# Decoder stack with attention, convolution, recurrent heads and product-key expert layer

A Trainium2 kernel in Tile, and a series of changes to it. Each change is traced through the code, then its result is given.

The kernel runs 256 tokens of width 1024 through several layers in one unrolled program, as two token tiles of 128 partitions. `Stream` loads packed weights in plan order into `raw` tiles and splits each half into a rounded `wh` and a remainder `wl`, so that `mm3` builds a product from three matmuls into PSUM. Activations pass between layers as transposed pairs from `new_xT`, which alternates between `xpa` and `xp`, and as row-major tiles such as `h4` and `mixed`. The last layer picks product-key experts, adds the first tile's gates into the DRAM tile `gd` by accumulating scatters, and builds the second tile's gates on chip. Tile orders engines and DMAs through the tiles they touch, gives out slots at the first write, and in this kernel drops ordering only where `declare_no_dep` says so.

## The inputs

The reference program's inputs, by name, type and shape:

~~~text
x: float32 [1, 256, 1024]
attn_w_qkv: float32 [1, 1024, 3072]
attn_w_o: float32 [1, 1024, 1024]
attn_lambda_q1: float32 [1, 64]
attn_lambda_k1: float32 [1, 64]
attn_lambda_q2: float32 [1, 64]
attn_lambda_k2: float32 [1, 64]
attn_subln_g: float32 [1, 128]
conv_w_in: float32 [1, 1024, 3072]
conv_w: float32 [1, 3, 1024]
conv_w_out: float32 [1, 1024, 1024]
ffn_w_gate: float32 [2, 1024, 2816]
ffn_w_up: float32 [2, 1024, 2816]
ffn_w_down: float32 [2, 2816, 1024]
ln1_g: float32 [2, 1024]
ln1_b: float32 [2, 1024]
ln2_g: float32 [2, 1024]
ln2_b: float32 [2, 1024]
mem_2: float32 [1, 256, 1024]
mix_norm_g_2: float32 [1, 1024]
w_in_2: float32 [1, 1024, 3592]
conv_w_2: float32 [1, 4, 1024]
conv_b_2: float32 [1, 1024]
igate_b_2: float32 [1, 4]
fgate_b_2: float32 [1, 4]
mlstm_norm_g_2: float32 [1, 512]
sb_norm_g_2: float32 [1, 512]
w_out_2: float32 [1, 1024, 1024]
xattn_norm_g_2: float32 [1, 1024]
mem_norm_g_2: float32 [1, 1024]
xattn_wq_2: float32 [1, 1024, 1024]
xattn_wkv_2: float32 [1, 1024, 2048]
xattn_wo_2: float32 [1, 1024, 1024]
ffn_norm_g_2: float32 [1, 1024]
peer_wq_2: float32 [1, 1024, 2048]
peer_subkeys_2: float32 [1, 8, 2, 128, 128]
peer_u_2: float32 [1, 16384, 1024]
peer_v_2: float32 [1, 16384, 1024]
final_norm_g_2: float32 [1024]
~~~

## The kernel

This version passes the check below. Parts that the changes do not touch are left out, as marked.

~~~python
import math
from contextlib import ExitStack
import numpy as np
import concourse.bass as bass
import concourse.tile as tile
from concourse import mybir
from concourse._compat import with_exitstack
F32 = mybir.dt.float32
I32 = mybir.dt.int32
F32R = mybir.dt.float32r
BF = mybir.dt.bfloat16
U32 = mybir.dt.uint32
AF = mybir.ActivationFunctionType
OP = mybir.AluOpType
AX = mybir.AxisListType
PSUM = bass.MemoryType.PSUM
S = 256
D = 1024
KT = 8
DFF = 2816
NFT = DFF // 128
CW = 2048
HW = 1024
ALPHA = 4.0 ** 0.25
LAM_INIT = 0.8 - 0.6 * math.exp(-0.3 * 0)
NEG = -1.0e30
NE = 128
NZ = 32
CRED0, CRED1 = 2.0, 1.3
HOT0 = 91
def stat_pack(w):
    k, f = w.shape
    a = w.reshape(k // 128, 128, f // 128, 128).transpose(2, 1, 0, 3)
    return a.reshape(f // 128, 128, (k // 128) * 128)
def pair(a, b):
    return np.concatenate([a, b], axis=1)
def mov_pack(w):
    k, n = w.shape
    a = w.reshape(k // 128, 128, n // 512, 512).transpose(2, 1, 0, 3)
    a = a.reshape(n // 512, 128, (k * 4) // CW, CW).transpose(0, 2, 1, 3)
    return [a[i, j] for i in range(a.shape[0]) for j in range(a.shape[1])]
def down_pack(w):
    k, n = w.shape
    a = w.reshape(k // 256, 2, 128, n).transpose(0, 2, 1, 3).reshape(k // 256, 128, 2 * n)
    return [a[i] for i in range(k // 256)]
# ... lines 46 to 72 left out
def plan_back():
    return [("pq", i) for i in range(8)] + [("u", i) for i in range(NE // 2)] + [("v", i) for i in range(NE // 2)]
def prep(inp):
    g = {k: np.asarray(v) for k, v in inp.items()}
    ch = {}
    def put(name, lst):
        for i, a in enumerate(lst):
            ch[(name, i)] = a
# ... lines 81 to 110 left out
    A = {}
# ... lines 112 to 138 left out
def consts():
# ... lines 140 to 144 left out
    C = np.ones((128, S), f)
# ... lines 146 to 160 left out
    iota = np.tile(i.astype(f)[None], (128, 1))
# ... lines 162 to 164 left out
CST = {"ident": (0, 128), "iota": (128, 128), "tok": (256, 2)}
# ... lines 166 to 168 left out
NCST = NC0 + 128 * 7
class Stream:
    def __init__(self, nc, plan, src, raw, pools, nfront, rb, hb, look):
        self.nc, self.plan, self.src = nc, plan, src
        self.raw, self.pools, self.nfront, self.rb, self.hb, self.look = raw, pools, nfront, rb, hb, look
# ... lines 174 to 178 left out
    def dma(self, n):
        while self.nd < min(n, len(self.plan)):
            t = self.raw.tile([128, CW], F32, name="raw", bufs=self.rb)
# ... lines 182 to 190 left out
    def parts(self, n):
        return [slice(0, 512), slice(512, HW)] if n == 0 else [slice(0, HW)]
    def pre(self, n):
        while self.np < min(n, 2 * len(self.plan)):
# ... lines 195 to 197 left out
            h = sp.tile([128, HW], F32R, name="wh", bufs=self.hb)
            for s in self.parts(self.np):
                self.nc.scalar.activation(h[:, s], self.R[i][:, k * HW:(k + 1) * HW][:, s], AF.Copy)
            self.T[self.np] = (h, sp.tile([128, HW], F32R, name="wl", bufs=self.hb))
            self.np += 1
    def split(self, n):
        while self.ns < min(n, 2 * len(self.plan)):
            self.pre(self.ns + 1)
            while self.mid:
                self.mid.pop(0)()
            i, k = divmod(self.ns, 2)
            h, l = self.T[self.ns]
            for s in self.parts(self.ns):
                self.sub[k].tensor_tensor(l[:, s], self.R[i][:, k * HW:(k + 1) * HW][:, s], h.bitcast(F32)[:, s],
                                             op=OP.subtract)
            self.ns += 1
            if k == 1:
                del self.R[i]
                self.dma(i + 1 + self.rb)
    def get(self, key):
        assert self.plan[self.i] == key, (self.plan[self.i], key)
        i = self.i
        self.i += 1
        def half(k):
            n = 2 * i + k
            self.split(n + 1 + self.look)
            return self.T[n]
        return half
@with_exitstack
def body(ctx, tc, I, O):
    nc = tc.nc
    V, A, P, G = nc.vector, nc.scalar, nc.tensor, nc.gpsimd
    ctx.enter_context(tc.manual_schedule())
    cpool = ctx.enter_context(tc.tile_pool(name="cpool", bufs=1))
    rpool = ctx.enter_context(tc.tile_pool(name="rpool", bufs=2))
    xpa = ctx.enter_context(tc.tile_pool(name="xpa", bufs=1))
    small = ctx.enter_context(tc.tile_pool(name="small", bufs=4))
    dp = ctx.enter_context(tc.tile_pool(name="dp", bufs=1, space=bass.MemoryType.DRAM))
    mm = ctx.enter_context(tc.tile_pool(name="mm", bufs=4, space=PSUM))
    accp = ctx.enter_context(tc.tile_pool(name="accp", bufs=1, space=PSUM))
    def bank():
        return mm.tile([128, 512], F32, name="mm")
    def sm(shape, dt=F32, name="sm", bufs=None):
        return small.tile(shape, dt, name=name, **({} if bufs is None else dict(bufs=bufs)))
    fctx = ExitStack()
    sp2 = ctx.enter_context(tc.tile_pool(name="sp2", bufs=3))
    cst = cpool.tile([128, NC0], F32, name="cst")
    fcp = fctx.enter_context(tc.tile_pool(name="fcp", bufs=1))
    cst2 = fcp.tile([128, NCST - NC0], F32, name="cst2")
    ident = cst[:, 0:128]
    def C(n):
        a, w = CST[n]
        return cst[:, a:a + w] if a < NC0 else cst2[:, a - NC0:a - NC0 + w]
    lamt = fcp.tile([128, 256], F32, name="lamt")
    cols = cpool.tile([128, 65], F32, name="cols")
    gs = cpool.tile([128, 1], F32, name="gs")
    nlam = cpool.tile([128, 1], F32, name="nlam")
    nhalf = cpool.tile([128, 8], F32, name="nhalf")
    def vec(i, pool=None):
        t = (pool or fp).tile([128, D], F32, name="gb", bufs=3)
        G.dma_start(t, I["vec"][i:i + 1, :].to_broadcast([128, D]))
        return t
    def set_exp_ln():
        A.add_instruction(mybir.InstLoadActFuncSet(name=nc.get_next_instruction_name(), act_func_set_id=6,
                                                   engine=mybir.EngineType.Activation, ins=[], outs=[]))
    def inv_sqrt(a, n, name):
        r = sm([128, n], name=name, bufs=1)
        A.activation(r, a, AF.Ln)
        A.activation(r, r, AF.Exp, scale=-0.5)
        u = sm([128, n], name=name + "u", bufs=1)
        V.tensor_tensor(u, a, r, op=OP.mult)
        V.scalar_tensor_tensor(u, u, -0.5, r, op0=OP.mult, op1=OP.mult)
        V.scalar_tensor_tensor(r, u, 1.5, r, op0=OP.add, op1=OP.mult)
        return r
    def inv_sqrt_pool(a, n, name):
        r = sm([128, n], name=name)
        G.tensor_tensor(r, a, nhalf[:, :n], op=OP.pow)
        return r
    def rsq(v, eps, scale, n, name="rs", f=inv_sqrt_pool):
        a = sm([128, n], name=name + "a", bufs=1 if n >= 8 else None)
        V.tensor_scalar(a, v, scale, eps, op0=OP.mult, op1=OP.add)
        return f(a, n, name)
    def mm3(ps, lh, ll, rh, rl, first, last):
        P.matmul(ps, lh, rh, start=first, stop=False)
        P.matmul(ps, lh, rl, start=False, stop=False)
        P.matmul(ps, ll, rh, start=False, stop=last)
    FRESH = {}
# ... lines 285 to 298 left out
    def proj_mov(pss, w, x, k0):
        for k in range(2):
            wk = w(k)
            for j in range(2):
                kt = k0 + 2 * k + j
                a = j * 512
                for t in range(2):
                    mm3(pss[t], x[0][:, kt, t * 128:t * 128 + 128], x[1][:, kt, t * 128:t * 128 + 128],
                        wk[0][:, a:a + 512], wk[1][:, a:a + 512], kt == 0, kt == KT - 1)
    def split_to(h, l, src):
        A.activation(h, src, AF.Copy)
        V.tensor_tensor(l, src, h.bitcast(F32), op=OP.subtract)
    def to_T(src, t, x, later=False):
        todo = []
        for hf in range(2):
# ... lines 314 to 321 left out
        def low():
            for h, l, p3 in todo:
                V.tensor_tensor(l, p3, h.bitcast(F32), op=OP.subtract)
# ... lines 325 to 328 left out
    def new_xT():
        xslot[0] ^= 1
        p = (xpa, xp)[xslot[0]]
        xh = p.tile([128, KT, S], F32R, name=f"xTh{xslot[0]}")
        xl = p.tile([128, KT, S], F32R, name=f"xTl{xslot[0]}")
        return xh, xl
    def acc_banks():
        return [[accp.tile([128, 512], F32, name=f"acc{t}{nb}") for nb in range(2)] for t in range(2)]
    def down_mm(acc, x, kt, t, w, j, first, last):
        wj = w(j)
        for nb in range(2):
            a = nb * 512
            mm3(acc[t][nb], x[0][:, kt, t * 128:t * 128 + 128], x[1][:, kt, t * 128:t * 128 + 128],
                wj[0][:, a:a + 512], wj[1][:, a:a + 512], first, last)
    LNS = {}
    OFF = (0, 1)
    junk = cpool.tile([128, D], BF, name="junk")
    def ln_a(t, nb, acc, h):
        if nb == 0:
            LNS[t] = (wp.tile([128, D], F32, name="r"), sm([128, 12], name="st"))
        r, st = LNS[t]
        s = slice(nb * 512, nb * 512 + 512)
        V.scalar_tensor_tensor(r[:, s], h[:, t, s], ALPHA, acc[t][nb], op0=OP.mult, op1=OP.add)
        V.bn_stats(st[:, nb * 6:nb * 6 + 6], r[:, s])
    def ln_b(t, hn, gb, bb):
# ... lines 354 to 360 left out
        for i, s in enumerate(hv):
# ... lines 362 to 364 left out
            else:
                V.scalar_tensor_tensor(hn[:, t, s], r[:, s], rs, bb[:, s], op0=OP.mult, op1=OP.add)
    def rms_rstd(src, f=inv_sqrt_pool):
        ss = sm([128, 1], name="ss")
        A.activation(junk, src, AF.Square, accum_out=ss)
        return rsq(ss, 1e-6, 1.0 / D, 1, "rs1", f)
    def ss_half(src, nb, key):
        if nb == 0:
            LNS[key] = sm([128, 2], name="ssh")
        A.activation(junk[:, :512], src, AF.Square, accum_out=LNS[key][:, nb:nb + 1])
    def rms_b(src, key, gb):
        ss = LNS.pop(key)
        a = sm([128, 2], name="ssa")
        V.tensor_scalar(a[:, 0:1], ss[:, 0:1], 1.0 / D, 1e-6, op0=OP.mult, op1=OP.add)
        V.scalar_tensor_tensor(a[:, 1:2], ss[:, 1:2], 1.0 / D, a[:, 0:1], op0=OP.mult, op1=OP.add)
        rs = inv_sqrt_pool(a[:, 1:2], 1, "rs1")
        if "hg" in LNS:
            r = LNS.pop("hg")
            V.tensor_scalar(r[:, 0:512], r[:, 0:512], rs, None, op0=OP.mult)
            A.activation(r[:, 512:], r[:, 512:], AF.Copy, scale=rs)
            return r
        r = wp.tile([128, D], F32, name="r")
        for s in (slice(0, 512), slice(512, 1024)):
            V.scalar_tensor_tensor(r[:, s], src[:, s], rs, gb[:, s], op0=OP.mult, op1=OP.mult)
        return r
    def add_a(t, nb, acc, h, hn, gb):
# ... lines 391 to 393 left out
        if t == 1:
            if nb == 0:
                LNS["hg"] = wp.tile([128, D], F32, name="r")
# ... lines 397 to 431 left out
    def finish(acc, items, fa, fb, x, *rest, **kw):
        finish_any(acc, items, fa, fb, x, *rest, **kw)
        FRESH[id(x[0])] = x[0]
    def finish_any(acc, items, fa, fb, x, fa0=(), fb0=(), two=False, early=0, first=2, warm=0):
        if fb0 and not two:
            W.sub = [V, G]
# ... lines 438 to 477 left out
    sp = fctx.enter_context(tc.tile_pool(name="sp", bufs=3))
    hp = fctx.enter_context(tc.tile_pool(name="hp", bufs=2))
    fp = fctx.enter_context(tc.tile_pool(name="fp", bufs=1))
    xp = fctx.enter_context(tc.tile_pool(name="xp", bufs=1))
    wp = fctx.enter_context(tc.tile_pool(name="wp", bufs=2))
    kvp = fctx.enter_context(tc.tile_pool(name="kvp", bufs=1))
    mctx = ExitStack()
    mtp = mctx.enter_context(tc.tile_pool(name="mtp", bufs=1))
    front, back = plan_front(), plan_back()
    def src(i):
        if i < len(front):
            return I["ws"][i]
        n, c = back[i - len(front)]
        return I[{"pq": "pq", "u": "us", "v": "vs"}[n]][c]
    W = Stream(nc, front + back, src, rpool, (sp2, sp), len(front), 2, 3, 2)
    h0 = hp.tile([128, 2, D], F32, name="h")
    xT = new_xT()
    xraw = kvp.tile([128, KT, S], F32, name="kmT")
    xsrc = I["xT"].rearrange("p (a b) -> p a b", a=KT)
    lctx = ExitStack()
    lp = lctx.enter_context(tc.tile_pool(name="lp", bufs=2))
    rope = lp.tile([128, 512], F32, name="rope", bufs=1)
    mem_in = [wp.tile([128, D], F32, name="r") for t in range(2)]
    g_mem = fp.tile([128, D], F32, name="gb", bufs=3)
# ... lines 502 to 510 left out
    def x_load(a, b, e=nc.sync):
        e.dma_start(xraw[:, a:b, :], xsrc[:, a:b, :])
    def x_split(a, b):
        split_to(xT[0][:, a:b, :], xT[1][:, a:b, :], xraw[:, a:b, :])
# ... lines 515 to 524 left out
    v0 = kvp.tile([128, 2, D], F32, name="vm")
# ... lines 526 to 544 left out
    mTh = mtp.tile([128, KT, S], F32R, name="mTh")
    mTl = mtp.tile([128, KT, S], F32R, name="mTl")
    mT = (mTh, mTl)
    kmT = kvp.tile([128, KT, S], F32, name="kmT")
    ROT = [(q + 8) % 16 if q < 16 else q for q in range(32)]
    QK, SC, AT, ON = {}, {}, {}, {}
    def abank(name, ok):
        return accp.tile([128, 512], F32, name=name) if ok else bank()
    def qk_proj(h):
# ... lines 554 to 557 left out
        raw = lp.tile([128, 512], F32, name="qkraw")
        A.activation(raw, ps, AF.Copy)
        QK[h] = raw
    def qk_rot(h):
        raw = QK.pop(h)
        sw = lp.tile([128, 512], F32, name="qksw")
# ... lines 564 to 566 left out
        qk = lp.tile([128, 512], F32, name="qk")
# ... lines 568 to 571 left out
    def scores(h):
        qk = QK.pop(h)
        pc = [abank(f"acc1{c}", h < 6) for c in range(2)]
        at = lp.tile([128, 384], F32, name="at")
# ... lines 576 to 587 left out
        pe = lp.tile([128, 2, 384], F32, name="pe")
# ... lines 589 to 606 left out
    def pv_a(h):
# ... lines 608 to 611 left out
        aT = lp.tile([128, 384], F32, name="aT")
        A.activation(aT, ps[:, :384], AF.Copy)
        AT[h] = aT
    def pv_b(h):
# ... lines 616 to 622 left out
        on = lp.tile([128, 256], F32, name="on")
# ... lines 624 to 627 left out
    def pv_n(h):
        po, on, r = ON.pop(h)
        for t in range(2):
            ts = slice(t * 128, t * 128 + 128)
            V.tensor_scalar(on[:, ts], po[:, ts], r[:, t:t + 1], None, op0=OP.mult)
        ON[h] = on
# ... lines 634 to 644 left out
    def w_o(acc, x, name, i, ts=(0, 1)):
        if (name, i) not in wo:
            wo[name, i] = W.get((name, i))
        w = wo[name, i]
        for j in range(2):
            for t in ts:
                kt = 2 * i + j
                down_mm(acc, x, kt, t, w, j, kt == 0, kt == KT - 1)
    MK = {}
    def mem_k0(i):
        MK[i] = w, ps = (W.get(("mk", i)), bank())
        proj_stat(ps[:, :256], w, 0, mT)
    def mem_k1(i):
        w, ps = MK.pop(i)
        proj_stat(ps[:, 256:], w, 1, mT)
        A.activation(kmT[:, 2 * i:2 * i + 2, :], ps.rearrange("p (a b) -> p a b", a=2), AF.Copy)
    vm = kvp.tile([128, 2, D], F32, name="vm")
    VM = {}
    def mem_v(i):
        nb, hf = divmod(i, 2)
        if hf == 0:
            VM[nb] = [bank(), bank()]
        w = W.get(("mv", i))
        proj_mov(VM[nb], w, mT, hf * 4)
        if hf == 1:
            for t in range(2):
                A.activation(vm[:, t, nb * 512:nb * 512 + 512], VM[nb][t], AF.Copy)
    def mem_norm(t):
        r = mem_in[t]
        rs = rms_rstd(r)
        V.scalar_tensor_tensor(r, r, rs, g_mem, op0=OP.mult, op1=OP.mult)
# ... lines 676 to 718 left out
    def ln_boundary(acc, items, h, gi, fa0, fb0, early=0):
        hn = hp.tile([128, 2, D], F32, name="h")
        x = new_xT()
        gb, bb = vec(gi), vec(gi + 1)
        def fb(t):
            ln_b(t, hn, gb, bb)
            return hn[:, t, :]
        finish(acc, items, lambda t, nb: ln_a(t, nb, acc, h), fb, x, fa0, fb0, early=early)
        return hn, x
    def o_items(x, name, i0):
        r = []
        for i in range(i0, 4):
            w = W.get((name, i))
            r += [(x, 2 * i + j, w, j) for j in range(2)]
        return r
    f2ctx = ExitStack()
    wif = kvp.tile([128, 64], F32, name="wif")
    wih = kvp.tile([128, 64], F32R, name="wih")
    wil = kvp.tile([128, 64], F32R, name="wil")
    identb = kvp.tile([128, 128], BF, name="identb")
    mskb = kvp.tile([128, 128], BF, name="mskb")
    bif = kvp.tile([8, 1], F32, name="bif")
    nc.sync.dma_start(wif, I["wif"])
    nc.sync.dma_start(bif, I["bif"])
    h1, xT = ln_boundary(acc, o_items(oT, "wo0", 3), h0, 0, [lambda: mem_k0(1)], [lambda: mem_k1(1)], early=0)
    lctx.close()
    fp2 = f2ctx.enter_context(tc.tile_pool(name="fp2", bufs=2))
    gd = dp.tile([128 * NE * 128, 1], F32, name="gd")
    gz = gd.rearrange("(a p f) o -> a p (f o)", a=NZ, p=128)
    zt = fp2.tile([128, 256], F32, name="zt", bufs=1)
    V.memset(zt, 0.0)
    zn = [0]
    def zero():
        if True:
            n = gz.shape[2]
            nc.sync.dma_start(gz[zn[0]].rearrange("p (a b) -> p a b", b=256), zt[:, None, :].to_broadcast([128, n // 256, 256]))
            zn[0] += 1
    z0 = front.index(("gu0", 1))+2
    for z in range(NZ):
        W.after.setdefault(z0 + z * 6 // 8, []).append(zero)
    def ffn(i, x):
        acc = acc_banks()
        HT = {}
        wd = {}
        def gu(f):
# ... lines 764 to 767 left out
            s = fp2.tile([128, 256], F32, name="sil")
            A.activation(s, pg[:, :256], AF.Silu)
            V.tensor_tensor(s, s, pg[:, 256:], op=OP.mult)
            if f % 2 == 0:
                HT[f // 2] = (fp2.tile([128, 2, S], F32R, name="hTh", bufs=3),
                              fp2.tile([128, 2, S], F32R, name="hTl", bufs=3))
# ... lines 774 to 801 left out
    def conv_ew(c):
        pb, px = cps.pop(c)
        cs = fp2.tile([128, 256], F32, name="cs")
        A.activation(cs, pb[:, 256:], AF.Copy)
        u = fp2.tile([128, 258], F32, name="cu")
        V.memset(u[:, 0:2], 0.0)
        V.tensor_tensor(u[:, 2:], cs, px[:, :256], op=OP.mult)
        y = fp2.tile([128, 256], F32, name="cy")
# ... lines 810 to 814 left out
    for i in range(12):
        w = W.get(("cv", i))
        for k in range(2):
            c, j = cseq[2 * i + k]
            if j == 0:
                cps[c] = (bank(), bank())
            ps = cps[c][0][:, :256] if j == 0 else cps[c][0][:, 256:] if j == 1 else cps[c][1][:, :256]
            proj_stat(ps, w, k, xT)
            if j == 2:
                conv_ew(c)
    w_o(acc, cT, "cvo", 0)
    w_o(acc, cT, "cvo", 1)
    W.split(2 * W.i + 4)
    h3, xT = ln_boundary(acc, o_items(cT, "cvo", 2), h2, 4, [lambda: mem_k0(3)], [lambda: mem_k1(3)], early=0)
    acc, items = ffn(1, xT)
    h4 = hp.tile([128, 2, D], F32, name="h")
    gb, bb, gm = vec(6), vec(7), vec(8)
    xT = new_xT()
    def ln_rms(t):
        ln_b(t, h4, gb, bb)
        def rest():
            for nb in range(2):
                ss_half(h4[:, t, nb * 512:nb * 512 + 512], nb, ("ss", t))
            return rms_b(h4[:, t, :], ("ss", t), gm)
        return rest
    finish(acc, items, lambda t, nb: ln_a(t, nb, acc, h3), ln_rms, xT, [lambda: mem_v(0)], [lambda: mem_v(1)], True, early=0)
    f2ctx.close()
    mTo, mT = mT, new_xT()
    for k in range(2):
        G.dma_start(mT[k], mTo[k])
    mctx.close()
    xctx = ExitStack()
    mp = xctx.enter_context(tc.tile_pool(name="mp", bufs=2))
    KS = 128.0 ** -0.5
    gmx = vec(13)
    vx = mp.tile([128, 2, 4, 130], F32, name="vx", bufs=1)
    sgo = mp.tile([128, 2, 512], F32, name="sgo", bufs=1)
    vs = mp.tile([128, 2, 512], F32, name="vs", bufs=1)
    set_exp_ln()
    pg = bank()
    for i, j in ((0, 0), (1, 0), (0, 1)):
        for kt in range(KT):
            P.matmul(pg[0:8, :256], (wih, wil)[i][:, kt * 8:kt * 8 + 8], xT[j][:, kt, :], start=i + j + kt == 0,
                     stop=j == 1 and kt == KT - 1)
    FRESH.clear()
    zT = wp.tile([128, D], F32, name="r")[0:8, 0:256]
# ... lines 861 to 890 left out
    Rm = mp.tile([128, 4, 2, 128], F32, name="Rm", bufs=1)
    MX = sm([128, 3, 4], name="MX", bufs=1)
# ... lines 893 to 919 left out
    QKM, MQ = {}, {}
    def mqk(h, k):
        if k == 0:
            MQ[h] = (W.get(("mqk", h)), bank())
        w, ps = MQ[h]
        proj_stat(ps[:, k * 256:k * 256 + 256], w, k, xT)
        if k == 0:
            return
        del MQ[h]
        pad = wp.tile([128, D], F32, name="r")[:, 0:520].rearrange("p (a b) -> p a b", a=2)
        G.memset(pad[:, :, 0:3], 0.0)
        A.activation(pad[:, :, 3:259], ps.rearrange("p (a b) -> p a b", a=2), AF.Copy)
        y = QKM[h] = mp.tile([128, 2, 256], F32, name="qkm", bufs=4)
        for a in range(2):
            ft = a * 4 + h
            V.tensor_scalar(y[:, a, :], pad[:, a, 0:256], cols[:, 24 + 4 * ft:25 + 4 * ft], cols[:, 56 + ft:57 + ft],
                            op0=OP.mult, op1=OP.add)
            for j in range(1, 4):
                V.scalar_tensor_tensor(y[:, a, :], pad[:, a, j:j + 256], cols[:, 24 + 4 * ft + j:25 + 4 * ft + j],
                                       y[:, a, :], op0=OP.mult, op1=OP.add)
        mq_act.append(lambda: A.activation(y, y, AF.Silu))
    mq_act = []
    mixed = hp.tile([128, 2, D], F32, name="h")
    M1, M2 = {}, {}
    def ml_1(h):
        qk = QKM[h]
        ps = bank()
        for t in range(2):
            ts = slice(t * 128, t * 128 + 128)
            P.matmul(ps[:, ts], qk[:, 0, ts], qk[:, 1, ts], start=True, stop=True)
        P.transpose(ps[:, 256:384], qk[:, 1, 0:128], ident)
        pp = mp.tile([128, 256], F32, name="pp")
        V.scalar_tensor_tensor(pp, ps[:, :256], KS, Rm[:, h].rearrange("p a b -> p (a b)"), op0=OP.mult, op1=OP.mult)
        kw = mp.tile([128, 128], F32, name="kw")
        V.tensor_scalar(kw, ps[:, 256:384], ws[:, h:h + 1], None, op0=OP.mult)
        M1[h] = (pp, kw)
    def ml_2(h):
# ... lines 957 to 962 left out
        pt = mp.tile([128, 256], F32, name="pt")
        A.activation(pt, ps[:, :256], AF.Copy)
        cx = mp.tile([128, 130], F32, name="cx")
        V.tensor_copy(cx, ps[:, 256:386])
        M2[h] = (pt, cx)
    def ml_3(h):
# ... lines 969 to 973 left out
        xs = mp.tile([128, 130], F32, name="xs")
        A.activation(xs, ps[:, 260:390], AF.Copy, scale=ex[:, 2, h:h + 1])
        n1 = mp.tile([128, 130], F32, name="n1")
        V.tensor_tensor(n1, xs, ps[:, 130:260], op=OP.add)
        for t in range(2):
            num = ps[:, 0:130] if t == 0 else n1
            dn = sm([128, 1], name="dn")
            V.tensor_scalar(dn, num[:, 128:129], -1.0, ex[:, t, h:h + 1], op0=OP.mult, op1=OP.max)
            V.tensor_tensor(dn, dn, num[:, 128:129], op=OP.max)
            rc = sm([128, 1], name="rcd")
            V.reciprocal(rc, dn)
            hs = slice(h * 128, h * 128 + 128)
            V.scalar_tensor_tensor(mixed[:, t, hs], num[:, 0:128], rc, sgo[:, t, hs], op0=OP.mult, op1=OP.mult)
    def ml_ss():
        ss = sm([128, 8], name="ss8", bufs=1)
        for t in range(2):
            sq = wp.tile([128, D], F32, name="r")[:, 0:512]
            A.activation(sq, mixed[:, t, 0:512], AF.Square)
            G.tensor_tensor(mixed[:, t, 0:512], mixed[:, t, 0:512], gmx[:, 0:512], op=OP.mult)
            V.tensor_reduce(ss[:, 4 * t:4 * t + 4], sq.rearrange("p (a b) -> p a b", a=4), axis=AX.X, op=OP.add)
        V.tensor_scalar(ss, ss, 1.0 / 128, 1e-6, op0=OP.mult, op1=OP.add)
        return ss
    def ml_norm(ss):
        rs = inv_sqrt(ss, 8, "rs8")
        for t in (1, 0):
            for h in range(4):
                hs = slice(h * 128, h * 128 + 128)
                V.tensor_scalar(mixed[:, t, hs], mixed[:, t, hs], rs[:, 4 * t + h:4 * t + h + 1], None, op0=OP.mult)
    SZ, SA, SQ = {}, {}, {}
    def sq_proj(i, k):
        if k == 0:
            SQ[i] = (W.get(("sqk", i)), bank(), mp.tile([128, 512], F32, name="qks"))
        w, ps, q = SQ[i]
        proj_stat(ps[:, k * 256:k * 256 + 256], w, k, xT)
        if k == 0:
            A.activation(q[:, :256], ps[:, :256], AF.Copy, scale=0.125)
        else:
            V.tensor_copy(q[:, 256:], ps[:, 256:])
    def sb_z(i):
        q = SQ.pop(i)[2]
        zz = [accp.tile([128, 512], F32, name=f"acc{i % 2}{e}") if i < 3 else bank() for e in range(2)]
        for e in range(2):
            cp = slice(e * 64, e * 64 + 64)
            P.matmul(zz[e][:, 0:256], q[cp, 256:384], q[cp, 0:256], start=True, stop=False, skip_group_check=True)
        for e in range(2):
            cp = slice(e * 64, e * 64 + 64)
            P.matmul(zz[e][:, 256:384], q[cp, 384:512], q[cp, 128:256], start=False, stop=False,
                     skip_group_check=True)
        for e in range(2):
            az = mp.tile([128, 384], F32, name="az", bufs=3)
            A.activation(az, zz[e][:, :384], AF.Abs)
            A.activation(az, az, AF.Exp, scale=-1.0)
            A.activation(az, az, AF.Ln, bias=1.0)
            sv = mp.tile([128, 512], F32, name="spv")
            V.scalar_tensor_tensor(sv[:, :384], zz[e][:, :384], 0.0, az, op0=OP.max, op1=OP.add)
            s3 = sv.rearrange("p (a b) -> p a b", a=2)[:, :, 0:128]
            V.tensor_tensor(s3, s3, C("strict")[:, None, :].to_broadcast([128, 2, 128]), op=OP.mult)
            SZ[2 * i + e] = (zz[e], sv)
    def sb_c(h):
        z, sv = SZ[h]
        kw = dict(start=False, stop=False, skip_group_check=True)
        P.matmul(z[:, 0:256], C("ntrev"), sv[:, 0:256], **kw)
        P.matmul(z[:, 128:256], C("nones"), sv[:, 256:384], **kw)
        P.matmul(z[:, 256:384], C("ntrev"), sv[:, 256:384], **kw)
        P.matmul(z[:, 0:128], identb, mskb, **kw)
        P.matmul(z[:, 256:384], identb, mskb, start=False, stop=True, skip_group_check=True)
        aa = mp.tile([128, 384], F32, name="az", bufs=3)
        A.activation(aa, z[:, :384], AF.Exp)
        SA[h] = aa
    def sb_v(h):
        aa = SA.pop(h)
        z = SZ.pop(h)[0]
        hs = slice(h * 64, h * 64 + 64)
        P.matmul(z[:, 384:448], aa[:, 0:128], vs[:, 0, hs], start=True, stop=True)
        P.matmul(z[:, 448:512], aa[:, 128:256], vs[:, 0, hs], start=True, stop=False)
        P.matmul(z[:, 448:512], aa[:, 256:384], vs[:, 1, hs], start=False, stop=True)
        A.activation(mixed[:, :, 512 + h * 64:576 + h * 64], z[:, 384:512].rearrange("p (a b) -> p a b", a=2), AF.Copy)
    def sb_norm():
        ss = sm([128, 16], name="ss16", bufs=1)
        for t in range(2):
            sq = wp.tile([128, D], F32, name="r")[:, 0:512]
            A.activation(sq, mixed[:, t, 512:], AF.Square)
            G.tensor_tensor(mixed[:, t, 512:], mixed[:, t, 512:], gmx[:, 512:], op=OP.mult)
            V.tensor_reduce(ss[:, 8 * t:8 * t + 8], sq.rearrange("p (a b) -> p a b", a=8), axis=AX.X, op=OP.add)
        rs = rsq(ss, 1e-6, 1.0 / 64, 16, "rs16", inv_sqrt)
        for t in range(2):
            o = mixed[:, t, 512:]
            o3 = o.rearrange("p (a b) -> p a b", a=8)
            V.tensor_tensor(o3, o3, rs[:, 8 * t:8 * t + 8, None].to_broadcast([128, 8, 64]), op=OP.mult)
    def to_T_half(src, t, x, hf):
        ps = bank()
        for q in range(4):
            kt = hf * 4 + q
            P.transpose(ps[:, q * 128:q * 128 + 128], src[:, kt * 128:kt * 128 + 128], ident)
        p3 = ps.rearrange("p (a b) -> p a b", a=4)
        split_to(x[0][:, hf * 4:hf * 4 + 4, t * 128:t * 128 + 128], x[1][:, hf * 4:hf * 4 + 4, t * 128:t * 128 + 128], p3)
    for t in range(2):
        A.activation(vx[:, t, :, 0:128], pss[t].rearrange("p (a b) -> p a b", a=4), AF.Copy)
    W.sub = [G, V]
    for h in range(4):
        mqk(h, 0)
        if h == 0:
            for i in range(4):
                for t in range(2):
                    A.activation(Rm[:, i, t, :], Rm[:, i, t, :], AF.Exp, bias=nu[:, t, i:i + 1])
        mqk(h, 1)
        while len(mq_act) > 1:
            mq_act.pop(0)()
    pss = [bank(), bank()]
# ... lines 1083 to 1085 left out
    for t in range(2):
        A.activation(sgo[:, t, :], pss[t], AF.Sigmoid)
    W.sub = [V, V]
    sq_proj(0, 0)
    set_exp_ln()
    for hs in range(8):
        if hs > 0:
            sq_proj(hs // 2, hs % 2)
        if hs == 6:
            ml_norm(ss8)
        i, k = divmod(hs - 2, 2)
        if k == 0 and i > 0:
            sb_v(2 * i - 2)
            sb_v(2 * i - 1)
        if i >= 0:
            if k == 0:
                sb_z(i)
            elif i < 2:
                sb_c(2 * i)
                sb_c(2 * i + 1)
        if hs < 4:
            ml_1(hs)
        if 0 <= hs - 1 < 4:
            ml_2(hs - 1)
        if 0 <= hs - 2 < 4:
            ml_3(hs - 2)
        if hs == 5:
            ss8 = ml_ss()
            mxT = new_xT()
    to_T_half(mixed[:, 1, :], 1, mxT, 0)
    sb_c(4)
    to_T_half(mixed[:, 0, :], 0, mxT, 0)
    sb_c(5)
    acc = acc_banks()
    w_o(acc, mxT, "wout", 0, (1,))
    sb_z(3)
    sb_v(4)
    sb_v(5)
    w_o(acc, mxT, "wout", 1, (1,))
    w_o(acc, mxT, "wout", 0, (0,))
    sb_c(6)
    sb_c(7)
    w_o(acc, mxT, "wout", 1, (0,))
    sb_v(6)
    sb_v(7)
    W.sub = [G, V]
    sb_norm()
    mem_v(2)
    W.sub = [V, V]
    for t in range(2):
        to_T_half(mixed[:, t, :], t, mxT, 1)
    items = o_items(mxT, "wout", 2)
    xctx.close()
    h5 = hp.tile([128, 2, D], F32, name="h")
    gx = vec(9)
    xT = new_xT()
    finish(acc, items, lambda t, nb: add_a(t, nb, acc, h4, h5, gx), lambda t: rms_b(h5[:, t, :], ("ss", t), gx), xT,
           [lambda: mem_v(3)], early=2)
    xctx = ExitStack()
    ap = xctx.enter_context(tc.tile_pool(name="ap", bufs=2))
    acc = acc_banks()
    XQ, XP, XPT = {}, {}, {}
    oX = new_xT()
    def x_q(h):
        w = W.get(("xq", h))
# ... lines 1151 to 1153 left out
        q = ap.tile([128, 2, 256], F32, name="xqs")
        A.activation(q, ps.rearrange("p (a b) -> p a b", a=2), AF.Copy)
        XQ[h] = q
    def x_s(h):
# ... lines 1158 to 1167 left out
        pe = ap.tile([128, 2, 256], F32, name="xpe")
# ... lines 1169 to 1176 left out
    def x_t(h):
# ... lines 1178 to 1183 left out
        pt = ap.tile([128, 2, 256], F32, name="xpt")
# ... lines 1185 to 1211 left out
    h6 = hp.tile([128, 2, D], F32, name="h")
# ... lines 1213 to 1217 left out
    hs = dp.tile([128, 2, D], F32, name="hs")
# ... lines 1219 to 1221 left out
    bx = ctx.enter_context(tc.tile_pool(name="bx", bufs=2))
    bigp = ctx.enter_context(tc.tile_pool(name="bigp", bufs=1))
    big = bigp.tile([128, NE, S], F32, name="big")
# ... lines 1225 to 1229 left out
    QPT = [scr[:, 6656 + 512 * i:7168 + 512 * i] for i in range(2)]
# ... lines 1231 to 1234 left out
    slots = bx.tile([128, 4, S], F32, name="slots", bufs=1)
    ei, ej, best, gate = (slots[:, i, :].rearrange("p (t h k) -> p t h k", t=2, h=8) for i in range(4))
    iota, tok = C("iota"), C("tok")
    idx = bx.tile([128, 8, 16], I32, name="idx", bufs=1)
    RU = []
    def top16(src, n, vals, idx):
        V.max(vals[:, 0:8], src)
        V.max_index(idx[:, 0:8], vals[:, 0:8], src)
        V.match_replace(rep[:, :n], vals[:, 0:8], src, -3.0e38)
        V.max(vals[:, 8:16], rep[:, :n])
        V.max_index(idx[:, 8:16], vals[:, 8:16], rep[:, :n])
    def route(h, t):
        st = {}
        def half(p):
            v = bx.tile([128, 16], F32, name=f"tv{p}")
            ix = bx.tile([128, 16], U32, name=f"tx{p}")
            top16(SC4[h][:, t * 2 + p, :], 128, v, ix)
            xf = bx.tile([128, 16], F32, name=f"tf{p}")
            V.tensor_copy(xf, ix)
            st[p] = (v, xf)
        def pairs_a():
            c3 = cand.rearrange("p (a b) -> p a b", a=16)
            V.tensor_tensor(c3, st[0][0][:, :, None].to_broadcast([128, 16, 16]),
                            st[1][0][:, None, :].to_broadcast([128, 16, 16]), op=OP.add)
            px = st["px"] = bx.tile([128, 16], U32, name="px")
            v = best[:, t, h, 0:8]
            V.max(v, cand)
            V.max_index(px[:, 0:8], v, cand)
            V.match_replace(rep, v, cand, -3.0e38)
        def pairs_b():
            px = st["px"]
            v = best[:, t, h, 8:16]
            V.max(v, rep)
            V.max_index(px[:, 8:16], v, rep)
            ab = bx.tile([128, 2, 16], U32, name="ab")
            V.tensor_scalar(ab[:, 0, :], px, 4, None, op0=OP.logical_shift_right)
            V.tensor_scalar(ab[:, 1, :], px, 15, None, op0=OP.bitwise_and)
            af = bx.tile([128, 2, 16], F32, name="af")
            V.tensor_copy(af, ab)
            st["af"] = af
        def look(p):
            c3 = prod.rearrange("p (a b) -> p a b", a=16)
            V.tensor_tensor(c3, iota[:, None, 0:16].to_broadcast([128, 16, 16]),
                            st["af"][:, p, :, None].to_broadcast([128, 16, 16]), op=OP.is_equal)
            V.tensor_tensor(c3, c3, st[p][1][:, None, :].to_broadcast([128, 16, 16]), op=OP.mult)
            V.tensor_reduce((ei, ej)[p][:, t, h, :], c3, axis=AX.X, op=OP.add)
        return [(1.4, lambda: half(0)), (1.4, lambda: half(1)), (1.6, pairs_a), (1.2, pairs_b), (1.35, lambda: look(0)),
                (1.35, lambda: look(1))]
# ... lines 1283 to 1289 left out
    def p_q(i):
        w = W.get(("pq", i))
        ps = bank()
        proj_stat(ps[:, :256], w, 0, xT)
        pump(CRED0 if i < 4 else CRED1)
        proj_stat(ps[:, 256:], w, 1, xT)
        pump(CRED0 if i < 4 else CRED1)
        A.activation(QPT[i % 2], ps, AF.Copy)
    def p_s(i):
        q = QPT[i % 2]
        ps = bank()
        for t in range(2):
            for p in range(2):
                a = (2 * t + p) * 128
                P.matmul(ps[:, a:a + 128], q[:, p * 256 + t * 128:p * 256 + t * 128 + 128],
                         subk[:, (2 * i + p) * 128:(2 * i + p) * 128 + 128], start=True, stop=True)
        A.activation(SC4[i], ps.rearrange("p (a b) -> p a b", a=4), AF.Copy)
        RU.extend(route(i, 0))
    spacer = bx.tile([1, 1], F32, name="spacer", bufs=1)
    BATCH = [(0, 1), (1, 3), (3, 5), (5, 8)]
    def weights(t, a, b):
        g, v = gate[:, t, a:b, :], best[:, t, a:b, :]
        V.tensor_tensor(g, v, v[:, :, 0:1].to_broadcast([128, b - a, 16]), op=OP.subtract)
        A.activation(g, g, AF.Exp)
    def address(a, b):
        v = best[:, 0, a:b, :]
        V.scalar_tensor_tensor(v, ei[:, 0, a:b, :], float(NE), ej[:, 0, a:b, :], op0=OP.mult, op1=OP.add)
        V.tensor_scalar(v, v, 128.0, tok[:, 0:1], op0=OP.mult, op1=OP.add)
        V.tensor_copy(idx[:, a:b, :], v)
    def normal(t, a, b):
        g = gate[:, t, a:b, :]
        su = bx.tile([128, 8], F32, name="gsu")[:, 0:b - a]
        V.tensor_reduce(su, g, axis=AX.X, op=OP.add)
        V.reciprocal(su, su)
        V.tensor_tensor(g, g, su[:, :, None].to_broadcast([128, b - a, 16]), op=OP.mult)
    sent = []
    def scatter(h):
        for k in range(16):
            G.memset(spacer, 0.0)
            d = G.indirect_dma_start(
                out=gd, out_offset=bass.IndirectOffsetOnAxis(ap=idx[:, h, k:k + 1], axis=0),
                in_=gate[:, 0, h, k:k + 1], in_offset=None, compute_op=OP.add)
            for oh, o in sent:
                if oh == h:
                    tc.declare_no_dep(d.ins, o.ins, reason="other experts of one head")
            sent.append((h, d))
    def batch(a, b):
        def first():
            weights(0, a, b)
            address(a, b)
        def second():
            normal(0, a, b)
            for h in range(a, b):
                scatter(h)
        return [(0.5, first), (0.4, second)]
    for i in range(9):
        if i == 3:
            W.sub = [V, V]
        if i < 8:
            p_q(i)
        if i > 0:
            p_s(i - 1)
            for a, b in BATCH:
                if b == i:
                    RU.extend(batch(a, b))
    for i in range(8):
        RU.extend(route(i, 1))
    RU.extend([(0.5, lambda: weights(1, 0, 8)), (0.6, lambda: normal(1, 0, 8))])
    W.sub = [V, V]
    gv = gd.rearrange("(i j t) o -> i j (t o)", j=NE, t=128)
    GT = {}
    def g_load(c):
        if c == 0:
            GT["t"] = bx.tile([128, 4, 2, 128], F32, name="oj", bufs=1)
        GT[c] = GT["t"][:, c % 4]
        nc.sync.dma_start(GT[c], gv[:, 2 * c:2 * c + 2, :])
    def g_mul(c):
        if c < NE // 2:
            b = big[:, 2 * c:2 * c + 2, 0:128]
            G.tensor_tensor(b, b, GT.pop(c), op=OP.mult)
    for c in range(NE // 2):
        W.after[len(front) + back.index(("v", c))] = [lambda c=c: g_load(c)]
    AV = []
    AB = {}
    def asplit(j):
        if j < NE:
            h, l = AV[j if j < 2 else 2 + j % 4]
            split_to(h, l, big[:, j, :])
            AB[j] = (h, l)
    NC = NE // 2
    pend = []
    ET = bx.tile([128, 3, 128], F32, name="ET", bufs=1)
    HOT, HB = {}, [0]
    OI = bx.tile([128, 2, 4, 128], F32, name="oi", bufs=1)
    OJ = bx.tile([128, 2, 4, 128], F32, name="oj", bufs=1)
    def hot_T():
        ps = bank()
        for i, a in enumerate((0, 1, 3)):
            P.transpose(ps[:, i * 128:i * 128 + 128], slots[:, a, 128:256], ident)
        A.activation(ET, ps[:, :384].rearrange("p (a b) -> p a b", a=3), AF.Copy)
    def hot_make(g):
        ts = slice(124 - 4 * g, 128 - 4 * g)
        oi, oj = OI[:, g % 2], OJ[:, g % 2]
        io = iota[:, None, :].to_broadcast([128, 4, 128])
        V.tensor_tensor(oi, io, ET[:, 0, ts, None].to_broadcast([128, 4, 128]), op=OP.is_equal)
        for i in range(4):
            t = 124 - 4 * g + i
            V.tensor_scalar(oj[:, i, :], iota, ET[:, 1, t:t + 1], ET[:, 2, t:t + 1], op0=OP.is_equal, op1=OP.mult)
        HOT[g] = (oi, oj)
    def hot_mm(g, J):
        oi, oj = HOT.pop(g)
        ps = accp.tile([128, 512], F32, name=("acc00", "acc01", "acc10", "acc11")[g % 4])
        for i in range(4):
            P.matmul(ps[:, i * 128:i * 128 + 128], oi[:, i, :], oj[:, i, :], start=True, stop=True)
        pv = ps.rearrange("p (t j) -> p j t", t=4)
        b = big[:, :, 252 - 4 * g:256 - 4 * g]
        V.tensor_tensor(b[:, :J, :], b[:, :J, :], pv[:, :J, :], op=OP.mult)
        A.activation(b[:, J:, :], pv[:, J:, :], AF.Copy)
        HB[0] = g + 1
    def gelu(c, ps):
        n = 4 * HB[0]
        p3 = ps.rearrange("p (a b) -> p a b", a=2)
        b = big[:, 2 * c:2 * c + 2, :]
        A.activation(b[:, :, :S - n], p3[:, :, :S - n], AF.Gelu)
        if n:
            x = bx.tile([128, 2, 128], F32, name="gx", bufs=1)
            A.activation(x[:, :, :n], p3[:, :, S - n:], AF.Gelu)
            late.append(lambda: (V if n <= 48 else G).tensor_tensor(b[:, :, S - n:], b[:, :, S - n:], x[:, :, :n], op=OP.mult))
    late = []
    def gated():
        while late:
            late.pop(0)()
    for c in range(NC):
        w = W.get(("u", c))
        ps = bank()
        if 2 * c + 2 >= NE - 32:
            assert not RU
        for k in range(2):
            e = 2 * c + k - HOT0
            if 1 <= e < 33:
                hot_make(e - 1)
            w(k)
            while pend:
                pend.pop(0)()
            if c == NC - 1 and k == 1:
                g_mul(0)
                as0 = bx.tile([128, 4, 256], F32R, name="oi", bufs=1)
# ... lines 1437 to 1441 left out
            if e >= 0:
                assert not RU
            if e == 0:
                hot_T()
            gated()
            if 2 <= e < 34:
                hot_mm(e - 2, 2 * c)
        pend.append(lambda c=c, ps=ps: gelu(c, ps))
    pend.pop(0)()
    gated()
    acc = acc_banks()
    avs = xpa.tile([128, KT, S], F32R, name="xTh0")
    AV += [(avs[:, i, :], avs[:, 4 + i, :]) for i in range(4)]
    for c in range(NE // 2 - 1):
        w = W.get(("v", c))
        g_mul(c + 1)
        for k in range(2):
# ... lines 1459 to 1463 left out
            for t in range(2):
                ts = slice(t * 128, t * 128 + 128)
                for nb in range(2):
                    ns = slice(nb * 512, nb * 512 + 512)
# ... lines 1468 to 1477 left out
    h6 = rpool.tile([128, CW], F32, name="raw", bufs=2)
    nc.sync.dma_start(h6, hs.rearrange("p a b -> p (a b)"))
    gfin = rpool.tile([128, CW], F32, name="raw", bufs=2)
    nc.sync.dma_start(gfin[:, :D], I["vec"][12:13, :].to_broadcast([128, D]))
    def tail(t):
# ... lines 1483 to 1492 left out
        return r, rg, inv_sqrt_pool(a[:, 1:2], 1, "rs1")
    def put(t, r, rg, rs):
        V.tensor_scalar(r[:, 0:512], rg[:, 0:512], rs, None, op0=OP.mult)
        A.activation(r[:, 512:], rg[:, 512:], AF.Copy, scale=rs)
# ... lines 1497 to 1502 left out
_OUT_SHAPE = (1, S, D)
def kernel(**inputs):
# ... lines 1505 to 1510 left out
    for name, a in host.items():
        arrays[f"in_{name}_dram"] = a
        ins[name] = nc.dram_tensor(f"in_{name}_dram", a.shape, mybir.dt.from_np(a.dtype), kind="ExternalInput").ap()
    out = nc.dram_tensor("out_0_dram", _OUT_SHAPE, F32, kind="ExternalOutput").ap()
# ... lines 1515 to 1519 left out
~~~

## The check

Each version is built for the chip and then run in the instruction-level simulator with its race detector on. The run must end, and the outputs must be finite and agree with the reference within bounds. A version can fail by a data race (a PSUM bank conflict among them), a semaphore race, a deadlock, NaN or inf, wrong values, a read of memory that it has not written, or a refusal by the build. The simulator fills memory that was never written with NaN and refuses most reads of bytes that still belong to an earlier tile. Tile gives a tile its slot at its first write; tiles of one tag take their slots in the order in which the code first writes them, while other ready work may be reordered; a deadlock over slots is found when the kernel is built.

## Change 1, to the kernel above

~~~diff
--- before.py
+++ after.py
@@ -837,11 +837,12 @@
                 ss_half(h4[:, t, nb * 512:nb * 512 + 512], nb, ("ss", t))
             return rms_b(h4[:, t, :], ("ss", t), gm)
         return rest
+    mT2 = new_xT()
+    for k in range(2):
+        G.dma_start(mT2[k], mT[k])
     finish(acc, items, lambda t, nb: ln_a(t, nb, acc, h3), ln_rms, xT, [lambda: mem_v(0)], [lambda: mem_v(1)], True, early=0)
     f2ctx.close()
-    mTo, mT = mT, new_xT()
-    for k in range(2):
-        G.dma_start(mT[k], mTo[k])
+    mT = mT2
     mctx.close()
     xctx = ExitStack()
     mp = xctx.enter_context(tc.tile_pool(name="mp", bufs=2))
@@ -993,12 +994,10 @@
             V.tensor_reduce(ss[:, 4 * t:4 * t + 4], sq.rearrange("p (a b) -> p a b", a=4), axis=AX.X, op=OP.add)
         V.tensor_scalar(ss, ss, 1.0 / 128, 1e-6, op0=OP.mult, op1=OP.add)
         return ss
-    def ml_norm(ss):
-        rs = inv_sqrt(ss, 8, "rs8")
-        for t in (1, 0):
-            for h in range(4):
-                hs = slice(h * 128, h * 128 + 128)
-                V.tensor_scalar(mixed[:, t, hs], mixed[:, t, hs], rs[:, 4 * t + h:4 * t + h + 1], None, op0=OP.mult)
+    def ml_norm(rs, t):
+        for h in range(4):
+            hs = slice(h * 128, h * 128 + 128)
+            V.tensor_scalar(mixed[:, t, hs], mixed[:, t, hs], rs[:, 4 * t + h:4 * t + h + 1], None, op0=OP.mult)
     SZ, SA, SQ = {}, {}, {}
     def sq_proj(i, k):
         if k == 0:
@@ -1053,7 +1052,8 @@
         for t in range(2):
             sq = wp.tile([128, D], F32, name="r")[:, 0:512]
             A.activation(sq, mixed[:, t, 512:], AF.Square)
-            G.tensor_tensor(mixed[:, t, 512:], mixed[:, t, 512:], gmx[:, 512:], op=OP.mult)
+            for c in (slice(512, 768), slice(768, 1024)):
+                G.tensor_tensor(mixed[:, t, c], mixed[:, t, c], gmx[:, c], op=OP.mult)
             V.tensor_reduce(ss[:, 8 * t:8 * t + 8], sq.rearrange("p (a b) -> p a b", a=8), axis=AX.X, op=OP.add)
         rs = rsq(ss, 1e-6, 1.0 / 64, 16, "rs16", inv_sqrt)
         for t in range(2):
@@ -1069,7 +1069,6 @@
         split_to(x[0][:, hf * 4:hf * 4 + 4, t * 128:t * 128 + 128], x[1][:, hf * 4:hf * 4 + 4, t * 128:t * 128 + 128], p3)
     for t in range(2):
         A.activation(vx[:, t, :, 0:128], pss[t].rearrange("p (a b) -> p a b", a=4), AF.Copy)
-    W.sub = [G, V]
     for h in range(4):
         mqk(h, 0)
         if h == 0:
@@ -1092,7 +1091,8 @@
         if hs > 0:
             sq_proj(hs // 2, hs % 2)
         if hs == 6:
-            ml_norm(ss8)
+            rs8 = inv_sqrt(ss8, 8, "rs8")
+            ml_norm(rs8, 1)
         i, k = divmod(hs - 2, 2)
         if k == 0 and i > 0:
             sb_v(2 * i - 2)
@@ -1114,8 +1114,8 @@
             mxT = new_xT()
     to_T_half(mixed[:, 1, :], 1, mxT, 0)
     sb_c(4)
+    sb_c(5)
     to_T_half(mixed[:, 0, :], 0, mxT, 0)
-    sb_c(5)
     acc = acc_banks()
     w_o(acc, mxT, "wout", 0, (1,))
     sb_z(3)
@@ -1128,12 +1128,13 @@
     w_o(acc, mxT, "wout", 1, (0,))
     sb_v(6)
     sb_v(7)
-    W.sub = [G, V]
+    W.look = 1
     sb_norm()
     mem_v(2)
-    W.sub = [V, V]
-    for t in range(2):
-        to_T_half(mixed[:, t, :], t, mxT, 1)
+    to_T_half(mixed[:, 0, :], 0, mxT, 1)
+    W.split(2 * W.i + 2)
+    to_T_half(mixed[:, 1, :], 1, mxT, 1)
+    W.look = 2
     items = o_items(mxT, "wout", 2)
     xctx.close()
     h5 = hp.tile([128, 2, D], F32, name="h")
~~~

The change copies `mT` before `finish`, splits `ml_norm` by token tile, reorders `sb_c(5)`, and alters the `W.sub` and `W.look` settings and `sb_norm` slices. Two things are to be checked: whether the slot `mT2` takes has no remaining reader of its earlier tile when the copy lands, and whether both token halves of `mixed[:, :, 0:512]` are scaled by `rs8` before `to_T_half` reads them.

`new_xT` flips `xslot` and hands out `xTh0`/`xTl0` from `xpa` or `xTh1`/`xTl1` from `xp`, one slot each. `xT = new_xT()` takes one pair and `mT2` the other, which held the `xT` passed to `ffn(1, xT)`. That call is traced earlier, and `finish` receives the rebound `xT`. The two `G.dma_start` copies wait for the old pair's release, which depends on all its accessors. `mem_v(0)` and `mem_v(1)` only read `mT`. This place holds.

`ml_3` writes `mixed[:, t, hs]` for both tiles, and `ml_ss` multiplies both by `gmx` and fills 8 columns of `ss`, 4 per tile. The removed `ml_norm` looped `for t in (1, 0)`; the new one scales the four heads of a single `t`. Its only call is `ml_norm(rs8, 1)` at `hs == 6`, and `sb_norm` touches columns from 512 on.

Columns 0 to 3 of `rs8` are therefore never used. `to_T_half(mixed[:, 0, :], 0, mxT, 0)` transposes unnormalised heads, and `w_o` with `(0,)` adds them into `acc` for tokens 0 to 127, so those rows are wrong.

Verdict: it gives wrong values.

Result: the version gave wrong values.

~~~text
output 0 (1, 256, 1024): relative error 5.951e-01 (under 2e-2 is asked for); farthest at (0, 41, 447): -18.471378326416016 for 21.763010025024414
~~~

## Change 2, to the kernel above

~~~diff
--- before.py
+++ after.py
@@ -837,11 +837,12 @@
                 ss_half(h4[:, t, nb * 512:nb * 512 + 512], nb, ("ss", t))
             return rms_b(h4[:, t, :], ("ss", t), gm)
         return rest
+    mT2 = new_xT()
+    for k in range(2):
+        G.dma_start(mT2[k], mT[k])
     finish(acc, items, lambda t, nb: ln_a(t, nb, acc, h3), ln_rms, xT, [lambda: mem_v(0)], [lambda: mem_v(1)], True, early=0)
     f2ctx.close()
-    mTo, mT = mT, new_xT()
-    for k in range(2):
-        G.dma_start(mT[k], mTo[k])
+    mT = mT2
     mctx.close()
     xctx = ExitStack()
     mp = xctx.enter_context(tc.tile_pool(name="mp", bufs=2))
@@ -932,8 +933,8 @@
         y = QKM[h] = mp.tile([128, 2, 256], F32, name="qkm", bufs=4)
         for a in range(2):
             ft = a * 4 + h
-            V.tensor_scalar(y[:, a, :], pad[:, a, 0:256], cols[:, 24 + 4 * ft:25 + 4 * ft], cols[:, 56 + ft:57 + ft],
-                            op0=OP.mult, op1=OP.add)
+            A.activation(y[:, a, :], pad[:, a, 0:256], AF.Identity, bias=cols[:, 56 + ft:57 + ft],
+                         scale=cols[:, 24 + 4 * ft:25 + 4 * ft])
             for j in range(1, 4):
                 V.scalar_tensor_tensor(y[:, a, :], pad[:, a, j:j + 256], cols[:, 24 + 4 * ft + j:25 + 4 * ft + j],
                                        y[:, a, :], op0=OP.mult, op1=OP.add)
~~~

The change issues the copy of `mT` into a new pair before `finish`, and moves the first tap of the `mqk` convolution from the vector to the scalar engine. Two things are to be checked: whether `mT2` takes slots that no later instruction still reads as the earlier `xT`, and whether the `AF.Identity` activation yields the same scaled, biased tap from a fully written `pad`.

`new_xT` alternates between two pairs of one slot each, so after `xT = new_xT()` the pair `mT2` takes the slots of the `xT` given to `ffn(1, xT)`. That call is traced before the copies, and the name `xT` is rebound before `finish`, whose callbacks read `acc`, `h3`, `h4` and `mT`. The slots are given at the first write, the `G.dma_start`, which waits for the old pair's release behind all of its accessors. `mem_v(0)` and `mem_v(1)` only read the source `mT`, and `mT = mT2` precedes `mem_v(2)`.

`G.memset` writes columns 0 to 2 of `pad` and the `AF.Copy` writes 3 to 258. The first tap reads 0 to 255, all written. The ScalarE page of the Trainium skill gives `func(scale * in + bias)` with per-partition operands, and lists identity among the functions in every table set. `scale` and `bias` are the same columns of `cols` as before, up to 52 and 63 of 65. The vector taps read `y` behind that write, so the sum is the same up to rounding.

Verdict: it passes the check.

Result: the version passed the check.

## Change 3, on top of change 2

~~~diff
--- before.py
+++ after.py
@@ -994,12 +994,10 @@
             V.tensor_reduce(ss[:, 4 * t:4 * t + 4], sq.rearrange("p (a b) -> p a b", a=4), axis=AX.X, op=OP.add)
         V.tensor_scalar(ss, ss, 1.0 / 128, 1e-6, op0=OP.mult, op1=OP.add)
         return ss
-    def ml_norm(ss):
-        rs = inv_sqrt(ss, 8, "rs8")
-        for t in (1, 0):
-            for h in range(4):
-                hs = slice(h * 128, h * 128 + 128)
-                V.tensor_scalar(mixed[:, t, hs], mixed[:, t, hs], rs[:, 4 * t + h:4 * t + h + 1], None, op0=OP.mult)
+    def ml_norm(rs, t):
+        for h in range(4):
+            hs = slice(h * 128, h * 128 + 128)
+            V.tensor_scalar(mixed[:, t, hs], mixed[:, t, hs], rs[:, 4 * t + h:4 * t + h + 1], None, op0=OP.mult)
     SZ, SA, SQ = {}, {}, {}
     def sq_proj(i, k):
         if k == 0:
@@ -1054,7 +1052,8 @@
         for t in range(2):
             sq = wp.tile([128, D], F32, name="r")[:, 0:512]
             A.activation(sq, mixed[:, t, 512:], AF.Square)
-            G.tensor_tensor(mixed[:, t, 512:], mixed[:, t, 512:], gmx[:, 512:], op=OP.mult)
+            for c in (slice(512, 768), slice(768, 1024)):
+                G.tensor_tensor(mixed[:, t, c], mixed[:, t, c], gmx[:, c], op=OP.mult)
             V.tensor_reduce(ss[:, 8 * t:8 * t + 8], sq.rearrange("p (a b) -> p a b", a=8), axis=AX.X, op=OP.add)
         rs = rsq(ss, 1e-6, 1.0 / 64, 16, "rs16", inv_sqrt)
         for t in range(2):
@@ -1093,7 +1092,8 @@
         if hs > 0:
             sq_proj(hs // 2, hs % 2)
         if hs == 6:
-            ml_norm(ss8)
+            rs8 = inv_sqrt(ss8, 8, "rs8")
+            ml_norm(rs8, 1)
         i, k = divmod(hs - 2, 2)
         if k == 0 and i > 0:
             sb_v(2 * i - 2)
@@ -1101,6 +1101,8 @@
         if i >= 0:
             if k == 0:
                 sb_z(i)
+                if hs == 6:
+                    ml_norm(rs8, 0)
             elif i < 2:
                 sb_c(2 * i)
                 sb_c(2 * i + 1)
@@ -1115,8 +1117,8 @@
             mxT = new_xT()
     to_T_half(mixed[:, 1, :], 1, mxT, 0)
     sb_c(4)
+    sb_c(5)
     to_T_half(mixed[:, 0, :], 0, mxT, 0)
-    sb_c(5)
     acc = acc_banks()
     w_o(acc, mxT, "wout", 0, (1,))
     sb_z(3)
@@ -1129,12 +1131,13 @@
     w_o(acc, mxT, "wout", 1, (0,))
     sb_v(6)
     sb_v(7)
-    W.sub = [G, V]
+    W.look = 1
     sb_norm()
     mem_v(2)
-    W.sub = [V, V]
-    for t in range(2):
-        to_T_half(mixed[:, t, :], t, mxT, 1)
+    to_T_half(mixed[:, 0, :], 0, mxT, 1)
+    W.split(2 * W.i + 2)
+    to_T_half(mixed[:, 1, :], 1, mxT, 1)
+    W.look = 2
     items = o_items(mxT, "wout", 2)
     xctx.close()
     h5 = hp.tile([128, 2, D], F32, name="h")
~~~

The change calls `ml_norm` once per token tile, moves `sb_c(5)` ahead of a transpose, slices the `sb_norm` multiply, and replaces the late `W.sub` switch with `W.look` changes. Two things are to be checked: whether each half of `mixed[:, :, 0:512]` is scaled by `rs8` before its `to_T_half`, and whether the explicit `W.split` leaves `wh` and `wl` slots obtainable without a cycle.

`ml_3(3)` and then `ml_ss()` are traced at `hs == 5`. At `hs == 6`, `rs8` is computed from all 8 columns and `ml_norm(rs8, 1)` scales `mixed[:, 1, 0:512]`. In the same trip `divmod(4, 2)` gives `i = 2`, `k = 0`, so `sb_z(2)` runs and `ml_norm(rs8, 0)` scales the other tile. Both `to_T_half` calls with `hf = 0` follow the loop and read behind these writes. `sb_c(5)` allocates only `aa`, in the same `az` order, and needs `SZ[5]` from `sb_z(2)`. The two `sb_norm` slices together cover 512 to 1023.

Let `("wout", 1)` be plan entry m. With `look` 2 its second half split everything below half 2m+4. With `look` 1, `mem_v(2)` asks for 2m+4 and then 2m+5, which adds one half. `W.i` is then m+2, so `W.split(2 * W.i + 2)` asks for 2m+6, one more. With `hb` 3, half 2m+5 reuses the slots of half 2m+2 or an older one. The matmuls of those halves are already traced, so the slot waits point only backwards and close no circle.

Verdict: it passes the check.

Result: the version passed the check.

## Change 4, on top of change 3

~~~diff
--- before.py
+++ after.py
@@ -1069,7 +1069,6 @@
         split_to(x[0][:, hf * 4:hf * 4 + 4, t * 128:t * 128 + 128], x[1][:, hf * 4:hf * 4 + 4, t * 128:t * 128 + 128], p3)
     for t in range(2):
         A.activation(vx[:, t, :, 0:128], pss[t].rearrange("p (a b) -> p a b", a=4), AF.Copy)
-    W.sub = [G, V]
     for h in range(4):
         mqk(h, 0)
         if h == 0:
@@ -1131,13 +1130,12 @@
     w_o(acc, mxT, "wout", 1, (0,))
     sb_v(6)
     sb_v(7)
-    W.look = 1
+    W.sub = [G, V]
     sb_norm()
     mem_v(2)
-    to_T_half(mixed[:, 0, :], 0, mxT, 1)
-    W.split(2 * W.i + 2)
-    to_T_half(mixed[:, 1, :], 1, mxT, 1)
-    W.look = 2
+    W.sub = [V, V]
+    for t in range(2):
+        to_T_half(mixed[:, t, :], t, mxT, 1)
     items = o_items(mxT, "wout", 2)
     xctx.close()
     h5 = hp.tile([128, 2, D], F32, name="h")
~~~

The change drops the `W.sub = [G, V]` setting before the `mqk` loop and, around `sb_norm`, restores the `W.sub` switches and plain transpose loop in place of the `W.look` steps. Two things are to be checked: whether the `W.sub` inherited by the `mqk` loop gives an engine order without a cyclic wait, and whether splits on `G` beside `sb_norm` can obtain their `wl` slots.

`finish` before the `mqk` loop passes `two` as `True`, so `if fb0 and not two:` does not set `W.sub` there. Whatever the list holds, `self.sub[k].tensor_tensor` reads `self.R[i]` and `h` and writes `l`, all in SBUF, so `V` or `G` can run it. `half` asks for `n + 1 + self.look`, so with `look` 2 the newest half is n+2. Its `wl` slot, one of 3, held half n-1 or an older one, whose matmuls are already traced. Each split waits on its raw load, its `wh` and those matmuls, all earlier in the code, so no choice of engine closes a circle.

Around `sb_norm`, let `("wout", 1)` be entry m; everything below half 2m+4 is split. `mem_v(2)` asks for 2m+5 in `w(0)`, putting half 2m+4 on `G`, and for 2m+6 in `w(1)`, putting 2m+5 on `V`. `G` first has four multiplies of `mixed`, which need only `gmx`, loaded earlier, and the earlier `sb_v` copies and squares. The slots come from half 2m+1 or older and 2m+2 or older, and `proj_mov` traces the matmuls of `k = 0` before `w(1)`. Both slots are obtainable.

Verdict: it passes the check.

Result: the version passed the check.
